# A change to a kernel

A Trainium2 kernel in Tile. Each change is traced through the code before it is run; then its result is given, and at the end why.

## The inputs

From the reference program:

~~~python
D_MODEL = 1024
BATCH = 1
SEQ = 2048
DEPTH = 1
GRID_W = 64
CTX_LEN = 256
D_MIX = D_MODEL
C_CONV = D_MIX // 2
CONV_K = 31
N_HEADS = 8
QK_NOPE = 64
QK_ROPE = 32
V_DIM = 64
Q_LORA = 384
KV_LORA = 256
D_FF = 2816
FFN_K = 3
Q_BLOCK = 128
ROPE_THETA = 10000.0
LN_EPS = 1e-5
ALPHA = (2 * DEPTH) ** 0.25
BETA = (8 * DEPTH) ** -0.25
D_IN = 2 * C_CONV + Q_LORA + KV_LORA + QK_ROPE
SOFTMAX_SCALE = (QK_NOPE + QK_ROPE) ** -0.5
kernel_name = 'hybrid_conformer_mla_convffn_prefix_ctx'
_drawn_inputs = setup_inputs
def setup_inputs(seed: int = 0) -> dict:
    key = jax.random.key(seed)
    ks = jax.random.split(key, 32)
    L = DEPTH
    def nrm(k, shape, s):
        return s * jax.random.normal(k, shape, jnp.float32)
    return {
        'x': nrm(ks[0], (BATCH, SEQ, D_MODEL), 1.0),
        'c': nrm(ks[1], (BATCH, D_MODEL), 1.0),
        'ctx': nrm(ks[2], (BATCH, CTX_LEN, D_MODEL), 1.0),
        'c_ctx': nrm(ks[3], (D_MODEL,), 1.0),
        'w_ada': nrm(ks[4], (L, D_MODEL, 6 * D_MODEL), D_MODEL ** -0.5),
        'b_ada': nrm(ks[5], (L, 6 * D_MODEL), 0.02),
        'w_in': nrm(ks[6], (L, D_MODEL, D_IN), D_MODEL ** -0.5),
        'conv_dw_w': nrm(ks[7], (L, CONV_K, C_CONV), CONV_K ** -0.5),
        'conv_dw_b': nrm(ks[8], (L, C_CONV), 0.02),
        'conv_ln_g': 1.0 + nrm(ks[9], (L, C_CONV), 0.05),
        'conv_ln_b': nrm(ks[10], (L, C_CONV), 0.02),
        'q_norm_g': 1.0 + nrm(ks[11], (L, Q_LORA), 0.05),
        'w_uq': nrm(ks[12], (L, Q_LORA, N_HEADS * (QK_NOPE + QK_ROPE)), Q_LORA ** -0.5),
        'kv_norm_g': 1.0 + nrm(ks[13], (L, KV_LORA), 0.05),
        'w_ukv': nrm(ks[14], (L, KV_LORA, N_HEADS * (QK_NOPE + V_DIM)), KV_LORA ** -0.5),
        'w_o': nrm(ks[15], (L, D_MIX, D_MODEL), BETA * D_MIX ** -0.5),
        'b_o': nrm(ks[16], (L, D_MODEL), 0.02),
        'ln1_g': 1.0 + nrm(ks[17], (L, D_MODEL), 0.05),
        'ln1_b': nrm(ks[18], (L, D_MODEL), 0.02),
        'w_up': nrm(ks[19], (L, D_MODEL, 2 * D_FF), D_MODEL ** -0.5),
        'ffn_dw_w': nrm(ks[20], (L, FFN_K, 2 * D_FF), FFN_K ** -0.5),
        'ffn_dw_b': nrm(ks[21], (L, 2 * D_FF), 0.02),
        'w_down': nrm(ks[22], (L, D_FF, D_MODEL), BETA * D_FF ** -0.5),
        'b_down': nrm(ks[23], (L, D_MODEL), 0.02),
        'ln2_g': 1.0 + nrm(ks[24], (L, D_MODEL), 0.05),
        'ln2_b': nrm(ks[25], (L, D_MODEL), 0.02),
    }
def setup_inputs(seed=0):
    import zlib
    import numpy as np
    out = dict(_drawn_inputs(seed))
    spreads = {}
    factors = {'ctx': 8.0,
     'c_ctx': 3.424,
     'b_ada': 3.515,
     'conv_dw_b': 8.0,
     'conv_ln_g': 7.313,
     'conv_ln_b': 37.085,
     'q_norm_g': 8.0,
     'w_uq': 3.331,
     'kv_norm_g': 8.0,
     'b_o': 5.384,
     'ln1_b': 2.825,
     'ffn_dw_b': 7.625,
     'b_down': 5.432,
     'ln2_b': 2.812}
    for name, (base, spread) in spreads.items():
        noise = np.random.default_rng([zlib.crc32(name.encode()), seed]).standard_normal(out[name].shape)
        drawn = base * np.exp(spread * noise) if base else spread * noise
        out[name] = __import__('jax').numpy.asarray(drawn.astype(out[name].dtype))
    for name, factor in factors.items():
        out[name] = (out[name] * factor).astype(out[name].dtype)
    return out
~~~

## The kernel

This version passes the check below. Parts that the changes do not touch are left out, as marked.

~~~python
import math
from contextlib import ExitStack
import numpy as np
import concourse.bass as bass
import concourse.tile as tile
from concourse import mybir
from concourse.masks import make_identity
from concourse._compat import with_exitstack
F32 = mybir.dt.float32
F32R = mybir.dt.float32r
F16 = mybir.dt.float16
AF = mybir.ActivationFunctionType
ALU = mybir.AluOpType
AX = mybir.AxisListType
PSUM = bass.MemoryType.PSUM
DRAM = bass.MemoryType.DRAM
P = 128
D = 1024
KB = D // P
SEQ = 2048
NT = SEQ // P
CTX = 256
NKEY = CTX + SEQ
# ... lines 24 to 27 left out
NH = 8
QL = 384
KVL = 256
FF = 2816
NF = FF // P
EPS = 1e-5
ALPHA = 2.0 ** 0.25
SCALE = 96.0 ** -0.5
SHIFT = 14.0 * math.log(2.0)
HT = SEQ // 2
HW = HT + 2
US = HW // 3
PC = 256
PC3 = 320
DRS = ((4, 4, 3, 3), (2, 2, 1, 2), (0, 0, 0, 0))
DRQ = (5, 17)
DR = (0, 0, 0, 0, 1, 1, 1)
SUB = 384
HP = 400
# ... lines 47 to 56 stand in the diff
    V, S, G, T = nc.vector, nc.scalar, nc.gpsimd, nc.tensor
    dma = nc.sync.dma_start
    gdma = nc.gpsimd.dma_start
    def pool(es, name, bufs=1, space=None, side=None):
        kw = {"space": space} if space is not None else {}
        if side is not None:
            kw["side"] = side
        if space is None or space == PSUM:
            kw["reuse_waits"] = "tile"
        return es.enter_context(tc.tile_pool(name=name, bufs=bufs, **kw))
    def sub_lo(eng, lo, full, hi):
        eng.tensor_tensor(lo, full, hi.bitcast(F32), op=ALU.subtract)
    def mm3(ps, lh, ll, rh, rl, first, last):
        T.matmul(ps, lhsT=lh, rhs=rh, start=first, stop=False)
        T.matmul(ps, lhsT=lh, rhs=rl, start=False, stop=False)
        T.matmul(ps, lhsT=ll, rhs=rh, start=False, stop=last)
    const = pool(ctx, "const")
    dram = pool(ctx, "dram", space=DRAM)
    ident = const.tile([P, P], F32, name="ident")
    make_identity(nc, ident)
    mhalf = const.tile([P, 8], F32, name="mhalf")
    G.memset(mhalf, -0.5)
    ones = const.tile([P, P], F32, name="ones")
    G.memset(ones, 1.0)
# ... lines 81 to 95 left out
    d_q = dram.tile([NH, P, SEQ], F32, name="d_q")
    d_k = dram.tile([4, P, NKEY], F32, name="d_k")
    d_conv = dram.tile([4, P, SEQ], F32, name="d_conv")
    d_h2 = dram.tile([KB, P, SEQ], F32, name="d_h2")
    d_r2 = dram.tile([SEQ, D], F32, name="d_r2")
    d_attn = dram.tile([SEQ, NH, 64], F32, name="d_attn")
    d_vv = dram.tile([NH, P, NKB, 130], F16, name="d_vv")
    d_vec = dram.tile([2, P, D], F32, name="d_vec")
    d_v = dram.tile([4, P, SEQ], F32, name="d_v")
    d_act = dram.tile([NF, P, SEQ], F32, name="d_act")
    d_res = dram.tile([SEQ, 512], F32, name="d_res")
    def rstd_of(pl, var_ap, n=1):
        r = pl.tile([P, n], F32, tag="rstd", name="rstd", bufs=6)
        V.tensor_scalar(r, var_ap, EPS, None, op0=ALU.add)
        G.tensor_tensor(r, r, mhalf[:, 0:n], op=ALU.pow)
        return r
    def bn(pl, src, nchunk, mv):
        st = pl.tile([P, nchunk, 6], F32, tag="bnst", name="bnst", bufs=4)
        w = 512
        for i in range(nchunk):
            V.bn_stats(st[:, i, :], src[:, i * w:(i + 1) * w])
        V.bn_aggr(mv, st)
    e1 = ExitStack()
    ps1 = pool(e1, "ps1", space=PSUM)
# ... lines 120 to 124 left out
    conv_es = ExitStack()
    cvp = pool(conv_es, "cvp", side="left")
    e2 = ExitStack()
    p1 = pool(e2, "p1", side="right")
    ew = ExitStack()
    pw = pool(ew, "pw", side="left")
# ... lines 131 to 135 left out
    def x_load(n):
        src = t["ctx"][(n - NT) * P:(n - NT + 1) * P, :] if n >= NT else t["x"][n * P:(n + 1) * P, :]
        xts[n] = p1.tile([P, D], F32, tag="xt", name="xt", bufs=3)
        dma(xts[n], src)
    def x_stats(n):
        bn(p1, xts[n], 2, mvx[:, n, :])
        V.tensor_scalar(rst[:, n:n + 1], mvx[:, n, 1:2], EPS, None, op0=ALU.add)
        G.tensor_tensor(rst[:, n:n + 1], rst[:, n:n + 1], mhalf[:, 0:1], op=ALU.pow)
    def x_norm(n):
        V.tensor_scalar(xts[n], xts[n], mvx[:, n, 0:1], rst[:, n:n + 1], op0=ALU.subtract, op1=ALU.mult)
# ... lines 146 to 150 left out
    man1 = ExitStack()
# ... lines 152 to 157 left out
    def mod_rows(c0, ps):
        pt = ptile("padt")
        mrow = p1.tile([2, 512], F32, tag="f", name="mrow", bufs=1)
        S.copy(mrow, ps[0:2, :])
        yield
# ... lines 163 to 165 left out
        V.tensor_tensor(mod[:, b0:b0 + 4, :], pt[:, 0:8].rearrange("p (n two) -> p n two", two=2),
                        bada_col[:, b0:b0 + 4].unsqueeze(2).to_broadcast([P, 4, 2]), op=ALU.add)
        yield
    mr = None
    dacc = [cvp.tile([P, 512], F32, tag="cy", name="dacc", bufs=4) for _ in range(2)]
    for c0 in (0, 512, 1024):
        ps = ptile("pada")
        for k in range(KB):
            w = t2k("wada")
            dma(w, t["w_ada"][k * P:(k + 1) * P, c0:c0 + 512])
            T.matmul(ps[0:2, :], lhsT=s2[:, k, :], rhs=w, start=(k == 0), stop=(k == KB - 1))
            if mr is not None and k == 1:
                next(mr)
                mr = None
            if k % 3 == 2:
                kd = c0 // 512 * 2 + k // 3
                if kd < KB:
                    w = cvp.tile([P, 512], F32, tag="ctm", name="wadad", bufs=2)
                    dma(w, t["w_ada"][kd * P:(kd + 1) * P, 1536:2048])
                    for m in range(2):
                        if kd == 0:
                            V.tensor_scalar(dacc[m], w, s2[:, kd, m:m + 1], None, op0=ALU.mult)
                        else:
                            V.scalar_tensor_tensor(dacc[m], w, s2[:, kd, m:m + 1], dacc[m], op0=ALU.mult, op1=ALU.add)
        mr = mod_rows(c0, ps)
        next(mr)
# ... lines 192 to 196 left out
    for kd in range(6, KB):
        w = cvp.tile([P, 512], F32, tag="ctm", name="wadad", bufs=2)
        dma(w, t["w_ada"][kd * P:(kd + 1) * P, 1536:2048])
        for m in range(2):
            V.scalar_tensor_tensor(dacc[m], w, s2[:, kd, m:m + 1], dacc[m], op0=ALU.mult, op1=ALU.add)
# ... lines 202 to 206 left out
    next(mr)
    V.tensor_tensor(mod[:, 12:16, :], pt[:, 0:8].rearrange("p (n two) -> p n two", two=2),
                    bada_col[:, 12:16].unsqueeze(2).to_broadcast([P, 4, 2]), op=ALU.add)
    V.tensor_scalar(mod[:, 8:16, :], mod[:, 8:16, :], 1.0, None, op0=ALU.add)
    WIN = (("g", CONVC, 512, pw, 0), ("a", 0, 512, pw, 1), ("z2", D + 384, 288, p1, 0), ("z1", D, 384, p1, 1))
    win = {nm: ([], []) for nm, *_ in WIN}
    def w_in_ld():
        for nm, c0, w, pl, alt in WIN:
            for hk in range(2):
                rows = slice(hk * 512, (hk + 1) * 512)
                if alt == 0:
                    stg = cvp.tile([P, 4 * VW], F32, tag="v", name="stg", bufs=2)
                    sv = stg[:, 0:4 * w].rearrange("p (k n) -> p k n", k=4)
                    dma(sv, t["w_in"][rows, c0:c0 + w].rearrange("(k p) n -> p k n", p=P))
# ... lines 221 to 236 left out
    bg = []
    def drip(n):
        for _ in range(n):
            while bg:
                r = next(bg[0], None)
                if r is None:
                    bg.pop(0)
                    continue
                break
    def flush():
        while bg:
            drip(1)
# ... lines 249 to 254 left out
    def ada_bg():
        nxt = ada_ld(0)
        yield 1
        fin = None
        for q in range(8):
            acc = cvp.tile([P, 512], F32, tag="cy", name="macc", bufs=4)
            for hk in range(2):
                w = nxt
                if 2 * q + hk + 1 < 16:
                    nxt = ada_ld(2 * q + hk + 1)
# ... lines 265 to 274 left out
        for _ in range(2):
# ... lines 276 to 304 left out
        for _ in range(4):
# ... lines 306 to 309 left out
        for _ in range(4):
# ... lines 311 to 330 left out
    def conv_bg(groups, cvp, ptile, pc):
        vn = None
        for g in groups:
            need = min(4 * g + 4, NT - 1)
# ... lines 335 to 359 left out
            for tk in range(8):
# ... lines 361 to 379 left out
                if 0 <= i < 4:
# ... lines 381 to 383 left out
                    tok = g * 512 + i * P
# ... lines 385 to 387 left out
    def evac_x(n):
        m = 1 if n >= NT else 0
        f = p1.tile([P, KB, P], F32, tag="f", name="f", bufs=1)
        for k in range(KB):
            S.activation(f[:, k, :], tx[n][k // 4][:, (k % 4) * P:(k % 4 + 1) * P], AF.Identity,
                         scale=mod[:, 8 + k, m:m + 1], bias=mod[:, k, m:m + 1])
# ... lines 394 to 401 left out
    def mm_tok(name, n, w):
        ps = ptile(name)
# ... lines 404 to 467 left out
    for _ in range(4):
# ... lines 469 to 488 left out
    fb = col("ffn_b", 44)
# ... lines 490 to 553 left out
            wqr = [p3w.tile([P, 1024], F32, tag="wq", name="wq", bufs=3) for _ in range(3)]
# ... lines 555 to 632 left out
    def slot(fn=None):
# ... lines 634 to 655 left out
    for _ in range(5):
# ... lines 657 to 735 left out
    NCH, CW = 6, 1152
    ep = ExitStack()
    pso = pool(ep, "pso", space=PSUM)
    pss = pool(ep, "pss", space=PSUM)
    ewp = ExitStack()
    wpa = pool(ewp, "wpa", side="left")
    e4 = ExitStack()
    at = pool(e4, "at", side="left")
# ... lines 744 to 746 left out
    def scores(u):
# ... lines 748 to 753 left out
        for a in range(NCH):
            ps = pss.tile([P, 512], F32, tag="s", name="s", bufs=7)
# ... lines 756 to 762 left out
    def exps(sl, mx):
        ph = at.tile([P, 2, NKEY], F16, tag="ph", name="ph", bufs=PB[1])
        p32s = []
        for hf in range(2):
            p32 = at.tile([P, CW], F32, tag="p32", name="p32", bufs=PB[0])
            for a in range(3):
                S.activation(p32[:, a * SUB:(a + 1) * SUB], sl[hf * 3 + a][:, :SUB], AF.Exp, scale=SCALE,
                             bias=mx[:, NCH + 1:NCH + 2])
# ... lines 771 to 791 left out
        for kb in range(NKB):
# ... lines 793 to 816 left out
    g1b = wpa.tile([P, D], F32, name="g1b")
# ... lines 818 to 821 left out
    def wo_split(k, c, pl, eng):
        w = wst.pop((k, c)) if k < 4 else wraw[k][:, c * 512:(c + 1) * 512]
        sl = slice(c * 512, (c + 1) * 512)
        if c == 0:
            woh[k] = pl.tile([P, D], F32R, name=f"woh{k}")
            wol[k] = pl.tile([P, D], F32R, name=f"wol{k}")
        if k >= 4:
            V.scalar_tensor_tensor(w, w, rv_c[:, k - 4:k - 3], g1b[:, sl], op0=ALU.mult, op1=ALU.mult)
        else:
            V.tensor_tensor(w, w, g1b[:, sl], op=ALU.mult)
        S.copy(woh[k][:, sl], w)
        sub_lo(eng, wol[k][:, sl], w, woh[k][:, sl])
    def conv_split(cf, ch, cl, eng):
        S.copy(ch, cf)
        sub_lo(eng, cl, cf, ch)
    ys = {}
    def y_conv(tt, ch, cl):
        ys[tt] = [pss.tile([P, 512], F32, tag="s", name="y", bufs=7) for _ in range(2)]
        for c in range(2):
            sl = slice(c * 512, (c + 1) * 512)
            for k in range(4):
                mm3(ys[tt][c], ch[:, k, :], cl[:, k, :], woh[k][:, sl], wol[k][:, sl], k == 0, False)
    def y_attn(tt, ah, al):
        for c in range(2):
            sl = slice(c * 512, (c + 1) * 512)
            for k in range(4):
                mm3(ys[tt][c], ah[:, k, :], al[:, k, :], woh[4 + k][:, sl], wol[4 + k][:, sl], False, k == 3)
# ... lines 849 to 851 left out
    st, ex, pts = {}, {}, {}
# ... lines 853 to 856 left out
    for u in range(NU + LAG + 1):
        h, qt = divmod(u, NT)
        if u < NU:
            if h + 1 < NH and 1 <= qt <= KC:
                kl.append(k_load(h + 1, qt - 1, d_k))
            if h == 0 and KC + 1 <= qt <= 2 * KC:
                kl.append(k_load(1, qt - KC - 1, None))
            if qt % 4 == 0 and u + 4 < NU:
                ql_ = q_load(*divmod(u // 4 + 1, 4))
# ... lines 866 to 868 left out
            if u == WU - 2:
                dma(g1b, d_vec[0])
            if WU <= u < WU + 32 and u % 4 == 0:
                wo_ld((u - WU) // 8, (u - WU) // 4 % 2, wpa, 1)
            if u in (NU - 6, NU - 4):
                tt = (u - NU + 6) // 2
                early[tt] = atk.tile([P, 4, P], F32, tag="qst", name="cf", bufs=1)
                dma(early[tt], d_conv[:, :, tt * P:(tt + 1) * P].rearrange("j p n -> p j n"))
            if u >= NU - 12 and u % 3 == 0 and len(wraw) < 4:
# ... lines 878 to 880 left out
                wraw[k] = rw[:, (k % 2) * D:(k % 2 + 1) * D]
                dma(wraw[k], t["w_o"][k * P:(k + 1) * P, :])
            st = scores(u)
        if u - 1 in ex:
            pts[u - 1] = splits(*ex.pop(u - 1))
        w = u - LAG
        if u == NU:
            e4.close()
            e5 = ExitStack()
            wpb = pool(e5, "wpb", side="left")
        if u in (NU, NU + 2):
            y_conv((u - NU) // 2, *early[(u - NU) // 2])
        if w in pts:
            po = values(w, pts.pop(w))
        if w >= 1 and w % 4 == 0:
            combine(w - 1)
        if u < NU:
            ph, p32s = exps(*st)
# ... lines 899 to 902 left out
            if qt >= 2 and kl:
                k_split(*kl.pop(0))
            if qt % 4 == 1 and u + 4 < NU:
                qs_[u // 4 + 1] = q_split(ql_)
            if WU <= u < WU + 32 and u % 4 == 2:
                wo_split((u - WU) // 8, (u - WU) // 4 % 2, wpa, G)
            if u in (NU - 5, NU - 3):
# ... lines 910 to 912 left out
                conv_split(early[tt], e_hl[:, 0, tt], e_hl[:, 1, tt], G)
                early[tt] = (e_hl[:, 0, tt], e_hl[:, 1, tt])
        elif w < NU:
            evac(w, po)
            wo_split(4 + u - NU, 0, wpb, V)
            wo_split(4 + u - NU, 1, wpb, G)
    e4k.close()
    ec3 = ExitStack()
    c3p = pool(ec3, "c3p", side="right")
    xr, cfs, ats, ach, chs, nrm = {}, {}, {}, {}, {}, {}
    def w5_ldx(tt):
        xr[tt] = wpb.tile([P, D], F32, tag="x", name="x", bufs=3)
        dma(xr[tt], t["x"][tt * P:(tt + 1) * P, :])
    def w5_ld(tt):
        ats[tt] = wpb.tile([P, 384], F32, tag="at_", name="at_", bufs=2)
        dma(ats[tt], d_attn[tt * P:(tt + 1) * P, 0:6, :].rearrange("p h d -> p (h d)"))
    def w5_ldc(tt):
        cfs[tt] = wpb.tile([P, 4, P], F32, tag="cf", name="cf", bufs=2)
        dma(cfs[tt], d_conv[:, :, tt * P:(tt + 1) * P].rearrange("j p n -> p j n"))
    def w5_x(tt):
        S.activation(xr[tt], xr[tt], AF.Identity, scale=stats_m[:, tt, 0:1], bias=stats_m[:, tt, 1:2])
        G.tensor_tensor(xr[tt], xr[tt], g1b, op=ALU.add)
    def w5_conv(tt):
        h = wpb.tile([P, 4, P], F32R, tag="ch", name="ch", bufs=2)
        l = wpb.tile([P, 4, P], F32R, tag="cl", name="cl", bufs=2)
        conv_split(cfs.pop(tt), h, l, G)
        chs[tt] = (h, l)
    def w5_atr(tt):
        p = pso.tile([P, 512], F32, tag="o", name="otr", bufs=1)
        for j in range(4):
            T.transpose(p[:, j * P:(j + 1) * P], ats[tt][:, j * P:(j + 1) * P] if j < 3 else oh7[:, tt, :], ident)
        return p
    def w5_at(tt, p):
        h = wpb.tile([P, 4, P], F32R, tag="ah", name="ah", bufs=2)
        l = wpb.tile([P, 4, P], F32R, tag="al", name="al", bufs=2)
        pv = p.rearrange("p (j n) -> p j n", j=4)
        S.copy(h, pv)
        V.tensor_tensor(l, pv, h.bitcast(F32), op=ALU.subtract)
        ach[tt] = (h, l)
    def w5_res(tt):
        x = xr[tt]
        st_ = wpb.tile([P, 2, 6], F32, tag="bnst", name="bnst", bufs=2)
        mv = wpb.tile([P, 2], F32, tag="mv", name="mv", bufs=2)
        for c in range(2):
            sl = slice(c * 512, (c + 1) * 512)
            V.tensor_tensor(x[:, sl], ys[tt][c], x[:, sl], op=ALU.add)
            V.bn_stats(st_[:, c, :], x[:, sl])
        V.bn_aggr(mv, st_)
        ys.pop(tt)
        r = rstd_of(wpb, mv[:, 1:2])
        nb = wpb.tile([P, 1], F32, tag="nb", name="nb", bufs=2)
        V.scalar_tensor_tensor(nb, mv[:, 0:1], -1.0, r, op0=ALU.mult, op1=ALU.mult)
        nrm[tt] = (r, nb)
    def w5_norm(tt):
        x = xr[tt]
        r, nb = nrm.pop(tt)
        S.activation(x, x, AF.Identity, scale=r, bias=nb)
        dma(d_r2[tt * P:(tt + 1) * P, :], x)
    def w5_htr(tt):
        ps = []
        for hf in range(2):
            p = pss.tile([P, 512], F32, tag="s", name="htr", bufs=7)
            for j in range(4):
                k = hf * 4 + j
                T.transpose(p[:, j * P:(j + 1) * P], xr[tt][:, k * P:(k + 1) * P], ident)
            ps.append(p)
        return ps
    def w5_h2(tt, ps):
        h2 = wpb.tile([P, KB, P], F32, tag="h2", name="h2", bufs=1)
        for k in range(KB):
# ... lines 983 to 1101 stand in the diff
            r[nm] = w_tile(nm)
            dma(r[nm], t["w_up"][blk, :, kb * 4:kb * 4 + 4, :])
        return r
    def w_sum(r, j):
        if j == 0:
            r["s1"] = w_tile("s1")
            V.tensor_tensor(r["s1"], r["a21"], r["a22"], op=ALU.add)
        elif j == 1:
            r["s2"] = w_tile("s2")
            V.tensor_tensor(r["s2"], r["s1"], r["a11"], op=ALU.subtract)
        elif j == 2:
            r["s3"] = w_tile("s3")
            V.tensor_tensor(r["s3"], r["a11"], r["a21"], op=ALU.subtract)
        elif j == 3:
            r["s4"] = w_tile("s4")
# ... lines 1117 to 1124 stand in the diff
    def prod(j, half, wp_, ps):
        wh, wl = wp_
        hh, hl = hop[half, OPS[j]]
        for k in range(4):
            for n, (lw, rx) in enumerate(((wh, hh), (wh, hl), (wl, hh))):
                for s_ in range(2):
                    T.matmul(ps[:, s_, :HB], lhsT=lw[:, k, :], rhs=rx[:, k, s_ * HB:(s_ + 1) * HB],
                             start=(k == 0 and n == 0), stop=(k == 3 and n == 2))
    def cps(nm):
        return ps6.tile([P, 2, 512], F32, tag="c", name=nm, bufs=4)
    def pv_(ps):
        return ps[:, :, :HB]
    def v2(ap):
        return ap.rearrange("p (s n) -> p s n", s=2)
    def eu(nm):
        return fx.tile([P, HC], F32, tag=nm, name=nm, bufs=1)
    def conv3(half, blk, c, y):
        o = 1 if half == 0 else HT - (SEQ + 1 - 2 * HC)
        S.activation(y, c[:, o:o + HT], AF.Identity, scale=fw[:, blk, 1:2], bias=fb[:, blk:blk + 1])
        a = 1 if half == 0 else 0
# ... lines 1145 to 1178 stand in the diff
            if j == 0:
                S.copy(v2(e1t), pv_(ps))
            else:
                V.tensor_tensor(v2(adds[j][0]), pv_(ps), v2(adds[j][1]), op=ALU.add)
            if j == 4:
# ... lines 1184 to 1200 stand in the diff
                yt["b"] = fx.tile([P, HT], F32, tag="yb", name="yb", bufs=1)
                conv3(half, NF + f, cb, yt["b"])
            def f1():
                yt["a"] = fx.tile([P, HT], F32, tag="ya", name="ya", bufs=2)
                conv3(half, f, ca, yt["a"])
            def f2():
                S.activation(yt["a"], yt["a"], AF.Silu)
            def f3():
                V.tensor_tensor(yt["a"], yt["a"], yt["b"], op=ALU.mult)
                dma(d_act[f, :, half * HT:(half + 1) * HT], yt["a"])
            return [f0, f1, f2, f3]
        tail = fin()
    for fn in tail:
# ... lines 1214 to 1292 stand in the diff
    def acc_mk(tt):
# ... lines 1294 to 1344 stand in the diff
def _tables():
    tok = np.arange(SEQ)
    inv = np.power(np.float32(10000.0), -np.arange(8, dtype=np.float32) / np.float32(8.0)).astype(np.float32)
    row = (tok // 64).astype(np.float32)
    colm = (tok % 64).astype(np.float32)
    ang = np.concatenate([row[:, None] * inv, colm[:, None] * inv], axis=-1)
    cs, sn = np.cos(ang), np.sin(ang)
    rot = np.stack([cs, sn], axis=1).reshape(NT, P, 2, 16).transpose(1, 0, 2, 3)
    one = np.ones((64, SEQ), np.float32)
    rope = np.concatenate([cs.T, cs.T, sn.T, sn.T], axis=0)
    qtab = np.stack([np.concatenate([one, rope]), np.concatenate([rope, one])])
    return np.ascontiguousarray(rot, dtype=np.float32), np.ascontiguousarray(qtab, dtype=np.float32)
def arrays_of(inputs):
    f = {k: np.asarray(v) for k, v in inputs.items()}
    a = {}
    a["x"] = f["x"].reshape(SEQ, D)
    a["ctx"] = f["ctx"].reshape(CTX, D)
    a["c_cols"] = np.stack([f["c"].reshape(KB, P), f["c_ctx"].reshape(KB, P)], axis=-1).transpose(1, 0, 2)
    a["w_ada"] = f["w_ada"][0]
    a["b_ada"] = _cols(f["b_ada"], 48)
    a["b_ada_row"] = f["b_ada"].reshape(6 * D)
# ... lines 1366 to 1381 left out
    a["b_o"] = f["b_o"].reshape(D)
    a["ln1_g"] = _cols(f["ln1_g"], KB)
    a["ln1_b"] = _cols(f["ln1_b"], KB)
    a["ln1_g_row"] = f["ln1_g"].reshape(D)
    a["ln1_b_row"] = f["ln1_b"].reshape(D)
    a["w_up"] = f["w_up"][0].reshape(KB, P, 2 * NF, P).transpose(2, 1, 0, 3)
    a["ffn_w"] = f["ffn_dw_w"][0].reshape(3, 2 * NF, P).transpose(2, 1, 0)
    a["ffn_b"] = _cols(f["ffn_dw_b"], 2 * NF)
    a["w_down"] = f["w_down"][0]
    a["b_down"] = f["b_down"].reshape(D)
    a["ln2_g"] = f["ln2_g"].reshape(D)
    a["ln2_b"] = f["ln2_b"].reshape(D)
    a["rot"], a["qtab"] = _tables()
    return {k: np.ascontiguousarray(v) for k, v in a.items()}
def kernel(**inputs):
# ... lines 1397 to 1402 left out
    out = nc.dram_tensor("out_0", (SEQ, D), F32, kind="ExternalOutput").ap()
# ... lines 1404 to 1406 left out
    return np.asarray(r.results[0]["out_0"]).reshape(1, SEQ, D)
~~~

## The check

Each version is built for the chip and then run in the instruction-level simulator with its race detector on. The run must end, and the outputs must be finite and agree with the reference within bounds. A version can fail by a data race, a semaphore race, a deadlock, NaN or inf, wrong values, a read of memory that it has not written, or a refusal by the build. The simulator fills memory that was never written with NaN and refuses most reads of bytes that still belong to an earlier tile. Tile gives a tile its slot at its first write; tiles of one tag take their slots in the order in which the code first writes them, while other ready work may be reordered; a deadlock over slots is found when the kernel is built.

## Change 1, to the kernel above

~~~diff
--- before.py
+++ after.py
@@ -47,10 +47,13 @@
 PB = (4, 4, 3)
 KN = (640, 832, 4)
 LFB = 4
-WQB = 11
+WQB = 9
 RNG = 6
+FRB = 6
+ACG = (2, 4, 5)
 W5C = 11
 W5D = (2, 2, 0)
+W5E = (1, 1, 2)
 @with_exitstack
 def layer(ctx, tc, t, out):
     nc = tc.nc
@@ -983,119 +986,72 @@
             S.activation(h2[:, k, :], ps[k // 4][:, (k % 4) * P:(k % 4 + 1) * P], AF.Identity, scale=G_c[:, k:k + 1], bias=B_c[:, k:k + 1])
         dma(d_h2[:, :, tt * P:(tt + 1) * P].rearrange("k p n -> p k n"), h2)
         xr.pop(tt)
-    bg.append(conv_bg((3,), c3p, lambda nm: pss.tile([P, 512], F32, tag="s", name=nm, bufs=7), PC3))
-    w5_ld(0)
-    bos = [wpb.tile([P, 512], F32, tag="cf", name="bo", bufs=2) for _ in range(2)]
-    for c in range(2):
-        dma(bos[c], t["b_o"][c * 512:(c + 1) * 512].partition_broadcast(P))
-    w5_ldx(0)
-    w5_ld(1)
-    for c in range(2):
-        G.tensor_tensor(g1b[:, c * 512:(c + 1) * 512], g1b[:, c * 512:(c + 1) * 512], bos[c], op=ALU.mult)
-    w5_at(0, w5_atr(0))
-    w5_x(0)
-    nc_ = 2
-    for tt in range(NT + 1):
-        if tt == W5C:
-            flush()
-            ec3.close()
-        while nc_ < NT and nc_ <= tt + 2 and (nc_ < 12 or tt >= W5C):
-            w5_ldc(nc_)
-            nc_ += 1
-        if tt + 1 < NT:
-            w5_ldx(tt + 1)
-        if tt + 2 < NT:
-            w5_ld(tt + 2)
-        if 2 <= tt < NT:
-            y_conv(tt, *chs.pop(tt))
-        if tt >= 1:
-            w5_res(tt - 1)
-        if 2 <= tt + 1 < NT:
-            w5_conv(tt + 1)
-        if tt >= 1:
-            w5_norm(tt - 1)
-        if tt + 1 < NT:
-            w5_x(tt + 1)
-        drip(W5D[0])
-        if tt + 1 < NT:
-            ap_ = w5_atr(tt + 1)
-        if tt < NT:
-            y_attn(tt, *ach.pop(tt))
-        drip(W5D[1])
-        if tt + 1 < NT:
-            w5_at(tt + 1, ap_)
-        if tt >= 1:
-            hp_ = w5_htr(tt - 1)
-        if tt >= 1:
-            w5_h2(tt - 1, hp_)
-        drip(W5D[2])
-    e5.close()
-    ewp.close()
-    ep.close()
-    e6 = ExitStack()
-    fu = pool(e6, "fu", side="right")
-    e7 = ExitStack()
-    fx = pool(e7, "fx", side="right")
-    ps6 = pool(e7, "ps6", space=PSUM)
     HC = 516
     HB = HC // 2
     NPR = 7
     OPS = ("b11", "t2", "b21", "t3", "t1", "t4", "b22")
     hop = {}
     def f_tile(nm):
-        return fx.tile([P, HC], F32, tag="f", name=nm, bufs=8)
+        return fr.tile([P, HC], F32, tag="f", name=nm, bufs=FRB)
+    def h_tile(i, nm):
+        pl = fr if i < 2 else fh
+        return (pl.tile([P, 4, HC], F32R, tag=f"hh{i}", name=nm + "h", bufs=1),
+                pl.tile([P, 4, HC], F32R, tag=f"hl{i}", name=nm + "l", bufs=1))
+    NEED = {"b11": ((0, 0),), "t2": ((0, 0), (0, 1), (1, 1)), "b21": ((1, 0),), "t3": ((0, 1), (1, 1)),
+            "t1": ((0, 0), (0, 1)), "t4": ((0, 0), (0, 1), (1, 0), (1, 1)), "b22": ((1, 1),)}
     def fill(half, which):
+        need = [q for q in ((0, 1), (1, 1), (0, 0), (1, 0)) if any(q in NEED[o] for o in which)]
+        def load(kk):
+            b = {}
+            for kb, nb in need:
+                f = f_tile("fb")
+                r0 = nb * HC + (-1 if half == 0 else SEQ + 1 - 2 * HC)
+                r1 = r0 + HC
+                a0, a1 = max(r0, 0), min(r1, SEQ)
+                if a0 > r0:
+                    G.memset(f[:, 0:a0 - r0], 0.0)
+                if a1 < r1:
+                    G.memset(f[:, HC - (r1 - a1):], 0.0)
+                dma(f[:, a0 - r0:a1 - r0], d_h2[kb * 4 + kk, :, a0:a1])
+                b[kb, nb] = f
+            return b
+        b = load(0)
+        yield
         for o in which:
-            i = OPS.index(o)
-            hop[half, o] = (fu.tile([P, 4, HC], F32R, tag=f"hh{i}", name="hh", bufs=1),
-                            fu.tile([P, 4, HC], F32R, tag=f"hl{i}", name="hl", bufs=1))
+            hop[half, o] = h_tile(OPS.index(o), "o")
+        def put(o, src, eng):
+            hh, hl = hop[half, o]
+            S.copy(hh[:, kk, :], src)
+            sub_lo(eng, hl[:, kk, :], src, hh[:, kk, :])
         for kk in range(4):
-            b = {}
-            for kb in range(2):
-                for nb in range(2):
-                    f = f_tile(f"b{kb}{nb}")
-                    r0 = nb * HC + (-1 if half == 0 else SEQ + 1 - 2 * HC)
-                    r1 = r0 + HC
-                    a0, a1 = max(r0, 0), min(r1, SEQ)
-                    if a0 > r0:
-                        G.memset(f[:, 0:a0 - r0], 0.0)
-                    if a1 < r1:
-                        G.memset(f[:, HC - (r1 - a1):], 0.0)
-                    dma(f[:, a0 - r0:a1 - r0], d_h2[kb * 4 + kk, :, a0:a1])
-                    b[kb, nb] = f
-                yield
-            src = {"b11": b[0, 0], "b21": b[1, 0], "b22": b[1, 1]}
-            def put(o, eng):
-                hh, hl = hop[half, o]
-                S.copy(hh[:, kk, :], src[o])
-                sub_lo(eng, hl[:, kk, :], src[o], hh[:, kk, :])
             if "b11" in which:
-                put("b11", V)
-                put("b21", G)
-            else:
-                put("b22", G)
+                put("b11", b[0, 0], G)
+            if "b21" in which:
+                put("b21", b[1, 0], G)
+            if "b22" in which:
+                put("b22", b[1, 1], G)
+            if "t3" in which:
+                t3 = f_tile("t3")
+                V.tensor_tensor(t3, b[1, 1], b[0, 1], op=ALU.subtract)
+            if "t2" in which or "t1" in which:
+                V.tensor_tensor(b[0, 1], b[0, 1], b[0, 0], op=ALU.subtract)
+                V.tensor_tensor(b[1, 1], b[1, 1], b[0, 1], op=ALU.subtract)
+            if "t4" in which:
+                V.tensor_tensor(b[1, 0], b[1, 0], b[1, 1], op=ALU.subtract)
+            if "t1" in which:
+                put("t1", b[0, 1], V)
+                put("t4", b[1, 0], V)
+            if "t2" in which:
+                put("t2", b[1, 1], V)
+            if "t3" in which:
+                put("t3", t3, V)
+            if kk < 3:
+                b = load(kk + 1)
             yield
-            if "t3" in which:
-                src["t3"] = f_tile("t3")
-                G.tensor_tensor(src["t3"], b[1, 1], b[0, 1], op=ALU.subtract)
-            V.tensor_tensor(b[0, 1], b[0, 1], b[0, 0], op=ALU.subtract)
-            src["t1"] = b[0, 1]
-            V.tensor_tensor(b[1, 1], b[1, 1], b[0, 1], op=ALU.subtract)
-            src["t2"] = b[1, 1]
-            yield
-            if "t2" in which:
-                put("t2", V)
-                put("t3", V)
-            else:
-                put("t1", V)
-                V.tensor_tensor(b[1, 0], b[1, 0], b[1, 1], op=ALU.subtract)
-                src["t4"] = b[1, 0]
-                put("t4", V)
-            yield
-    raws, wsp = {}, {}
+    raws, wsp, fills = {}, {}, []
     WOP = ("a11", "s2", "a12", "s3", "s1", "a22", "s4")
     def w_tile(nm):
-        return fu.tile([P, 4, P], F32, tag="wq", name=nm, bufs=WQB)
+        return fr.tile([P, 4, P], F32, tag="wq", name=nm, bufs=WQB)
     def w_ld(f):
         r = {}
         for nm, blk, kb in (("a11", f, 0), ("a21", NF + f, 0), ("a22", NF + f, 1), ("a12", f, 1)):
@@ -1117,8 +1073,8 @@
             V.tensor_tensor(r["s4"], r["a12"], r["s2"], op=ALU.subtract)
     def w_split(r, j):
         w = r[WOP[j]]
-        h = fx.tile([P, 4, P], F32R, tag="wuh", name="wuh", bufs=RNG)
-        l = fx.tile([P, 4, P], F32R, tag="wul", name="wul", bufs=RNG)
+        h = fr.tile([P, 4, P], F32R, tag="wuh", name="wuh", bufs=RNG)
+        l = fr.tile([P, 4, P], F32R, tag="wul", name="wul", bufs=RNG)
         S.copy(h, w)
         sub_lo(G, l, w, h)
         return h, l
@@ -1145,34 +1101,139 @@
         V.scalar_tensor_tensor(y[:, a:], c[:, o - 1 + a:o - 1 + HT], fw[:, blk, 0:1], y[:, a:], op0=ALU.mult, op1=ALU.add)
         z = HT - 1 if half == 1 else HT
         V.scalar_tensor_tensor(y[:, :z], c[:, o + 1:o + 1 + z], fw[:, blk, 2:3], y[:, :z], op0=ALU.mult, op1=ALU.add)
+    def first_prep():
+        for _ in fill(0, ("b11", "t2")):
+            yield 1
+        raws[0] = w_ld(0)
+        yield 1
+        for j in range(4):
+            w_sum(raws[0], j)
+        for j in range(RNG):
+            wsp[0, j] = w_split(raws[0], j)
+            yield 1
+        fills.append(fill(0, ("b21", "t3")))
+        next(fills[0])
+        yield 1
+    bg.append(conv_bg((3,), c3p, lambda nm: pss.tile([P, 512], F32, tag="s", name=nm, bufs=7), PC3))
+    w5_ld(0)
+    bos = [wpb.tile([P, 512], F32, tag="cf", name="bo", bufs=2) for _ in range(2)]
+    for c in range(2):
+        dma(bos[c], t["b_o"][c * 512:(c + 1) * 512].partition_broadcast(P))
+    w5_ldx(0)
+    w5_ld(1)
+    for c in range(2):
+        G.tensor_tensor(g1b[:, c * 512:(c + 1) * 512], g1b[:, c * 512:(c + 1) * 512], bos[c], op=ALU.mult)
+    w5_at(0, w5_atr(0))
+    w5_x(0)
+    nc_ = 2
+    for tt in range(NT + 1):
+        w5d = W5D if tt <= W5C else W5E
+        if tt == W5C:
+            flush()
+            ec3.close()
+            e6 = ExitStack()
+            fr = pool(e6, "fr", side="right")
+        if tt == W5C + 1:
+            bg.append(first_prep())
+        while nc_ < NT and nc_ <= tt + 2 and (nc_ < 12 or tt >= W5C):
+            w5_ldc(nc_)
+            nc_ += 1
+        if tt + 1 < NT:
+            w5_ldx(tt + 1)
+        if tt + 2 < NT:
+            w5_ld(tt + 2)
+        if 2 <= tt < NT:
+            y_conv(tt, *chs.pop(tt))
+        if tt >= 1:
+            w5_res(tt - 1)
+        if 2 <= tt + 1 < NT:
+            w5_conv(tt + 1)
+        if tt >= 1:
+            w5_norm(tt - 1)
+        if tt + 1 < NT:
+            w5_x(tt + 1)
+        drip(w5d[0])
+        if tt + 1 < NT:
+            ap_ = w5_atr(tt + 1)
+        if tt < NT:
+            y_attn(tt, *ach.pop(tt))
+        drip(w5d[1])
+        if tt + 1 < NT:
+            w5_at(tt + 1, ap_)
+        if tt >= 1:
+            hp_ = w5_htr(tt - 1)
+        if tt >= 1:
+            w5_h2(tt - 1, hp_)
+        drip(w5d[2])
+    e5.close()
+    ewp.close()
+    ep.close()
+    flush()
+    e9 = ExitStack()
+    fh = pool(e9, "fh", side="left")
+    ps6 = pool(e9, "ps6", space=PSUM)
+    e7 = ExitStack()
+    fx = pool(e7, "fx", side="left")
     prs = [(half, f) for half in range(2) for f in range(NF)]
-    bgf = []
     def fstep(n=1):
         for _ in range(n):
-            while bgf:
-                if next(bgf[0], 1) is None:
+            while fills:
+                if next(fills[0], 1) is None:
                     break
-                bgf.pop(0)
-    for _ in fill(0, OPS[:4]):
-        pass
-    raws[0] = w_ld(0)
-    for j in range(4):
-        w_sum(raws[0], j)
-    for j in range(RNG):
-        wsp[0, j] = w_split(raws[0], j)
-    for _ in fill(0, OPS[4:]):
-        pass
+                fills.pop(0)
+    fills.append(fill(0, ("t1", "t4", "b22")))
+    NGR = 6
+    NUD = 2 * NT
+    gran = {}
+    def g_ld(i):
+        u, g = divmod(i, NGR)
+        nb = min(4, NF - g * 4)
+        a = w_tile("act")
+        tok = (u % NT) * P
+        dma(a[:, 0:nb, :], d_act[g * 4:g * 4 + nb, :, tok:tok + P].rearrange("f p n -> p f n"))
+        gran[i] = a
+    def g_split(i):
+        nb = min(4, NF - (i % NGR) * 4)
+        a = gran.pop(i)
+        h = fr.tile([P, 4, P], F32R, tag="wuh", name="ah", bufs=RNG)
+        l = fr.tile([P, 4, P], F32R, tag="wul", name="al", bufs=RNG)
+        S.copy(h[:, 0:nb, :], a[:, 0:nb, :])
+        sub_lo(V if i % 3 or i >= NT * NGR else G, l[:, 0:nb, :], a[:, 0:nb, :], h[:, 0:nb, :])
+        gran[i] = (h, l)
+    wdt, wdr = {}, {}
+    def wd_ld(dh, g):
+        wdr[dh, g] = []
+        for f in range(g * 4, min(g * 4 + 4, NF)):
+            w = f_tile("wd")[:, 0:512]
+            dma(w, t["w_down"][f * P:(f + 1) * P, dh * 512:(dh + 1) * 512])
+            wdr[dh, g].append(w)
+    def wd_prep(dh, g):
+        hh, hl = h_tile((dh * 6 + g) % 7, "wd")
+        for kk, w in enumerate(wdr.pop((dh, g))):
+            S.copy(hh[:, kk, :512], w)
+            sub_lo(G if kk % 2 else V, hl[:, kk, :512], w, hh[:, kk, :512])
+        wdt[dh, g] = (hh, hl)
+    LU = len(prs) * NPR
+    fstep(4)
     tail = []
     for p, (half, f) in enumerate(prs):
-        nxt = p + 1 < len(prs)
-        if nxt:
+        last = p + 1 == len(prs)
+        if not last:
             raws[p + 1] = w_ld(prs[p + 1][1])
+        else:
+            wd_ld(0, 0)
+            for i in range(3):
+                g_ld(i)
         ca = fx.tile([P, 2 * HC], F32, tag="ca", name="ca", bufs=1)
         cb = fx.tile([P, 2 * HC], F32, tag="cb", name="cb", bufs=1)
         e1t, u2, u3, u4 = eu("e1"), eu("u2"), eu("u3"), eu("u4")
         adds = ((None, None), (u2, e1t), (ca[:, 0:HC], e1t), (u3, u2), (cb[:, HC:], u3), (cb[:, 0:HC], u3), (ca[:, HC:], u4))
         todo_ = tail
         tail = []
+        if f == NF - 1 and half == 0:
+            fills.append(fill(1, OPS[:4]))
+            fills.append(fill(1, OPS[4:]))
+            fstep()
         for j in range(NPR):
             ps = cps("prod")
             prod(j, half, wsp.pop((p, j)), ps)
@@ -1184,17 +1245,22 @@
                 V.tensor_tensor(v2(u4), pv_(ps), v2(u2), op=ALU.add)
             if todo_:
                 todo_.pop(0)()
-            if nxt and j < 4:
+            if not last and j < 4:
                 w_sum(raws[p + 1], j)
-            pj = divmod(p * NPR + j + RNG, NPR)
-            if pj[0] in raws:
-                wsp[pj] = w_split(raws[pj[0]], pj[1])
-            fstep()
+            i = p * NPR + j + RNG
+            if i < LU:
+                wsp[divmod(i, NPR)] = w_split(raws[i // NPR], i % NPR)
+            else:
+                g_split(i - LU)
+            if last and j < 6:
+                wd_prep(0, j)
+                if j < 5:
+                    wd_ld(0, j + 1)
+            if last:
+                g_ld(j + 3)
+            if fills and (p == 0 or half == 1 or j >= 3):
+                fstep(2 if p in (0, NF) and j < 2 else 1)
         raws.pop(p)
-        if f == NF - 1 and half == 0:
-            bgf.append(fill(1, OPS[:4]))
-            bgf.append(fill(1, OPS[4:]))
-            fstep(100)
         def fin(half=half, f=f, ca=ca, cb=cb):
             yt = {}
             def f0():
@@ -1214,79 +1280,57 @@
         fn()
     e7.close()
     e8 = ExitStack()
-    fd = pool(e8, "fd", side="right")
-    ps7 = pool(e8, "ps7", space=PSUM)
+    fd = pool(e8, "fd", side="left")
     rows = {}
-    for nm in ("ag", "ab", "l2g", "l2b"):
+    for nm in ("g2", "ag", "ab", "l2g", "l2b"):
         rows[nm] = fd.tile([P, D], F32, name=nm)
-    g2r = fd.tile([P, D], F32, tag="acc", name="g2r", bufs=3)
-    bdr = fd.tile([P, D], F32, tag="acc", name="bdr", bufs=3)
-    dma(g2r, d_vec[1])
-    dma(bdr, t["b_down"].partition_broadcast(P))
-    dma(rows["ag"], t["ln1_g_row"].partition_broadcast(P))
-    dma(rows["ab"], t["ln1_b_row"].partition_broadcast(P))
-    dma(rows["l2g"], t["ln2_g"].partition_broadcast(P))
-    dma(rows["l2b"], t["ln2_b"].partition_broadcast(P))
-    G.tensor_tensor(bdr, bdr, g2r, op=ALU.mult)
-    V.tensor_scalar(rows["ag"], rows["ag"], ALPHA, None, op0=ALU.mult)
-    V.scalar_tensor_tensor(rows["ab"], rows["ab"], ALPHA, bdr, op0=ALU.mult, op1=ALU.add)
-    wdt = {}
-    g2h = {}
-    def wd_prep(dh):
-        c = slice(dh * 512, (dh + 1) * 512)
-        g2h[dh] = fd.tile([P, 512], F32, tag="g2h", name="g2h", bufs=1)
-        dma(g2h[dh], d_vec[1, :, c])
-        for g in range(6):
-            i = (dh * 6 + g) % 7
-            hh = fu.tile([P, 4, HC], F32R, tag=f"hh{i}", name="wdh", bufs=1)
-            hl = fu.tile([P, 4, HC], F32R, tag=f"hl{i}", name="wdl", bufs=1)
-            for kk in range(4):
-                f = g * 4 + kk
-                if f >= NF:
-                    break
-                w = w_tile("wd").rearrange("p a b -> p (a b)")
-                dma(w, t["w_down"][f * P:(f + 1) * P, c])
-                V.tensor_tensor(w, w, g2h[dh], op=ALU.mult)
-                S.copy(hh[:, kk, :512], w)
-                sub_lo(G if kk % 2 else V, hl[:, kk, :512], w, hh[:, kk, :512])
-                wdt[dh, f] = (hh[:, kk, :512], hl[:, kk, :512])
-                yield
-    NFH = NF // 2
-    acts, afs = {}, {}
-    def act_ld(u, c):
-        tt = u % NT
-        a = fd.tile([P, NFH, P], F32, tag="af", name="af", bufs=2)
-        dma(a, d_act[c * NFH:(c + 1) * NFH, :, tt * P:(tt + 1) * P].rearrange("f p n -> p f n"))
-        afs[u, c] = a
-    def act_split(u, c):
-        a = afs.pop((u, c))
-        h = fd.tile([P, NFH, P], F32R, tag="ah", name="ah", bufs=2)
-        l = fd.tile([P, NFH, P], F32R, tag="al", name="al", bufs=2)
-        S.copy(h, a)
-        sub_lo(V, l, a, h)
-        acts[u, c] = (h, l)
+    accs = {}
+    def acc_t():
+        return fd.tile([P, D], F32, tag="acc", name="acc", bufs=3)
+    def res_t():
+        return fd.tile([P, 512], F32, tag="res", name="res", bufs=2)
+    def d_rows():
+        dma(rows["g2"], d_vec[1])
+        yield
+        bdr = acc_t()
+        dma(bdr, t["b_down"].partition_broadcast(P))
+        dma(rows["ag"], t["ln1_g_row"].partition_broadcast(P))
+        dma(rows["ab"], t["ln1_b_row"].partition_broadcast(P))
+        dma(rows["l2g"], t["ln2_g"].partition_broadcast(P))
+        dma(rows["l2b"], t["ln2_b"].partition_broadcast(P))
+        yield
+        G.tensor_tensor(bdr, bdr, rows["g2"], op=ALU.mult)
+        V.tensor_scalar(rows["ag"], rows["ag"], ALPHA, None, op0=ALU.mult)
+        V.scalar_tensor_tensor(rows["ab"], rows["ab"], ALPHA, bdr, op0=ALU.mult, op1=ALU.add)
+        yield
     def d_fin(u, ps):
         dh, tt = divmod(u, NT)
         if dh == 0:
-            o = fd.tile([P, 512], F32, tag="res", name="res", bufs=2)
-            S.copy(o, ps)
+            o = res_t()
+            V.tensor_tensor(o, ps, rows["g2"][:, 0:512], op=ALU.mult)
             dma(d_res[tt * P:(tt + 1) * P, :], o)
             return
-        acc, res = accs.pop(tt)
-        V.tensor_tensor(acc[:, 512:], ps, acc[:, 512:], op=ALU.add)
+        acc, y, st = accs.pop(tt)
+        V.tensor_tensor(y, ps, rows["g2"][:, 512:], op=ALU.mult)
+        V.tensor_tensor(acc[:, 512:], acc[:, 512:], y, op=ALU.add)
+        V.bn_stats(st[:, 1, :], acc[:, 512:])
+        nq = 2 if tt == NT - 1 else 1
         mv = fd.tile([P, 2], F32, tag="mv", name="mv", bufs=2)
-        bn(fd, acc, 2, mv)
+        V.bn_aggr(mv, st)
         r = rstd_of(fd, mv[:, 1:2])
         nb = fd.tile([P, 1], F32, tag="nb", name="nb", bufs=2)
         V.scalar_tensor_tensor(nb, mv[:, 0:1], -1.0, r, op0=ALU.mult, op1=ALU.mult)
-        S.activation(acc, acc, AF.Identity, scale=r, bias=nb)
-        V.tensor_tensor(acc, acc, rows["l2g"], op=ALU.mult)
-        (V if tt == NT - 1 else G).tensor_tensor(acc, acc, rows["l2b"], op=ALU.add)
-        dma(out[tt * P:(tt + 1) * P, :], acc)
-    accs = {}
+        for q in range(nq):
+            c = slice(q * D // nq, (q + 1) * D // nq)
+            S.activation(acc[:, c], acc[:, c], AF.Identity, scale=r, bias=nb)
+            V.tensor_tensor(acc[:, c], acc[:, c], rows["l2g"][:, c], op=ALU.mult)
+            (V if nq > 1 else G).tensor_tensor(acc[:, c], acc[:, c], rows["l2b"][:, c], op=ALU.add)
+            if nq > 1:
+                dma(out[tt * P:(tt + 1) * P, c], acc[:, c])
+        douts.append((tt, acc))
+    douts = []
     def acc_ld(tt):
-        acc = fd.tile([P, D], F32, tag="acc", name="acc", bufs=3)
-        res = fd.tile([P, 512], F32, tag="res", name="res", bufs=2)
+        acc, res = acc_t(), res_t()
         dma(acc, d_r2[tt * P:(tt + 1) * P, :])
         dma(res, d_res[tt * P:(tt + 1) * P, :])
         accs[tt] = (acc, res)
@@ -1294,51 +1338,59 @@
         acc, res = accs[tt]
         G.tensor_tensor(acc, acc, rows["ag"], op=ALU.mult)
         G.tensor_tensor(acc, acc, rows["ab"], op=ALU.add)
+    def acc_st(tt):
+        acc, res = accs[tt]
         V.tensor_tensor(acc[:, 0:512], acc[:, 0:512], res, op=ALU.add)
-    NUD = 2 * NT
-    for c in range(2):
-        act_ld(0, c)
-    wp0 = wd_prep(0)
-    for _ in range(4):
-        next(wp0)
-    act_split(0, 0)
-    for _ in range(4):
-        next(wp0)
-    act_split(0, 1)
-    for _ in wp0:
-        pass
-    wp1 = None
+        st = fd.tile([P, 2, 6], F32, tag="bnst", name="bnst", bufs=2)
+        V.bn_stats(st[:, 0, :], acc[:, 0:512])
+        accs[tt] = (acc, res, st)
+    dr_ = d_rows()
+    next(dr_)
     pend = None
     for u in range(NUD):
         dh, tt = divmod(u, NT)
-        if u == NT - 1:
-            wp1 = wd_prep(1)
-            for _ in range(4):
-                next(wp1)
-        if dh == 1:
-            acc_ld(tt)
-        ps = ps7.tile([P, 512], F32, tag="d", name="d", bufs=8)
-        for c in range(2):
-            if u + 1 < NUD:
-                act_ld(u + 1, c)
-            ah, al = acts.pop((u, c))
-            for i in range(NFH):
-                f = c * NFH + i
-                mm3(ps, ah[:, i, :], al[:, i, :], *wdt[dh, f], f == 0, f == NF - 1)
-            if c == 0 and pend is not None:
+        nt_ = u + 1 - NT
+        ps = cps("down")[:, 0, :]
+        for g in range(NGR):
+            i = u * NGR + g
+            nb = min(4, NF - g * 4)
+            ah, al = gran.pop(i)
+            hh, hl = wdt[dh, g]
+            for kk in range(nb):
+                mm3(ps, ah[:, kk, :], al[:, kk, :], hh[:, kk, :512], hl[:, kk, :512], g == 0 and kk == 0, g == NGR - 1 and kk == nb - 1)
+            if i + RNG < NUD * NGR:
+                g_split(i + RNG)
+            if i + NPR + 3 < NUD * NGR:
+                g_ld(i + NPR + 3)
+            if g == 1 and pend is not None:
                 d_fin(*pend)
                 pend = None
-            if u + 1 < NUD:
-                act_split(u + 1, c)
-        if dh == 1:
-            acc_mk(tt)
+            if g == 2 and u < 3:
+                next(dr_, None)
+            if 0 <= nt_ < NT:
+                if g == ACG[0]:
+                    acc_ld(nt_)
+                if g == ACG[1]:
+                    acc_mk(nt_)
+            if g == ACG[2] and douts:
+                tt_, acc_ = douts.pop()
+                dma(out[tt_ * P:(tt_ + 1) * P, :], acc_)
+            if dh == 1 and g == 3:
+                acc_st(tt)
+            if u == NT - 1:
+                if g == 0:
+                    wd_ld(1, 0)
+                    wd_prep(1, 0)
+                    wd_ld(1, 1)
+                elif g < 6:
+                    wd_prep(1, g)
+                    if g < 5:
+                        wd_ld(1, g + 1)
         pend = (u, ps)
-        if u == NT - 1:
-            for _ in wp1:
-                pass
     d_fin(*pend)
     man1.close()
     e8.close()
+    e9.close()
     e6.close()
 def _cols(a, n):
     return np.ascontiguousarray(np.reshape(a, (n, P)).T)
~~~

### Trace

1. The hunks, in order. (a) Constants: `WQB` 11→9; `FRB`, `ACG`, `W5E` new. (b) The w5 loop moves down; `f_tile`, `w_tile` and h/l tags 0-1 go to pool `fr`, tags 2-6 to `fh`; `fill` prefetches and loads only what `NEED` names. (c) `w_split` uses `fr`. (d) `first_prep` runs as a background generator in w5 at tt≥12; `fr` opens at tt=11; `fh`, `ps6`, `fx` open after w5. (e) The up-product loop gets new `fstep` timing, and its last trip prefetches granules of `d_act` and w_down. (f) The down phase: `ps6` tag "c", granules in tags wq/wuh/wul, g2 applied after the product, split statistics and delayed output DMAs.

2. Names. `first_prep` reads `fr`, `raws`, `wsp`, `fills`. `raws, wsp, fills = {}, {}, []` stands before the w5 loop. `fr` is bound at tt==11 and `bg.append(first_prep())` comes at tt==12. `fh` is first touched by `h_tile` with i≥2; does that happen before it opens? In `first_prep` only `("b11","t2")` allocates (indices 0, 1). The second fill gets one `next`, which ends at the `yield` before `h_tile`. `flush()` precedes `fh`, so the b21/t3 tiles come later, at `fstep(4)`. Closed.

3. Does the early fill read unwritten d_h2? Half 0 reads rows up to 2*516-1 = 1031, that is token tiles 0-8. `w5_h2(tt - 1)` at tt=11 has issued tile 10. All rows were issued earlier in the code, and Tile tracks the DRAM tile. Row -1 and row 2048 are covered by the memsets: for half 1, nb=1, r0=1533, r1=2049 and column 515 is set. Closed.

4. The `fill` algebra. For `b11,t2`: need = (0,1),(1,1),(0,0); t2 = b11q-(b01-b00), as before. For `b21,t3`: t3 = b[1,1]-b[0,1] with neither modified. For `t1,t4,b22`: b22 is put before `b[1,1]` is overwritten, and t4 = b[1,0]-t2. For `OPS[:4]` all four blocks load, and t3 is computed before the in-place subtractions. The operands are the same as before the change.

5. Slots of tag "f", 6. The widest case is four blocks plus t3 = 5, then `load(kk + 1)` wants 4 more, after every read of the first set in code order. The waits point backwards only, so there is no cycle.

6. Are operands ready before their products? p=0: `fstep(4)` does kk=0..3 of b21/t3. At j=0 the two steps exhaust that fill, load(0) of the third, then kk0; j=1 gives kk1, kk2; j=2 gives kk3. prod(4) comes at j=4. Good.
   p=21: one `fstep()` before the loop loads only; at j=3 the h tiles 0-3 are rewritten, after prod(3) has been issued. Tags 0-3 (bufs=1) are then free of half 0. j=3..6 do kk0..3, so prod(0) of p=22 finds all. At p=22, j=0: load and kk0 of tags 4-6, after prod(6) of p=21; j=1: kk1, kk2; j=2: kk3; before prod(4). Closed.

7. Tag "wq", 9 slots. At the start of p only s4 of p is unsplit (RNG 6 ahead), so 1+4 loads, then s1 makes 6, and s4 is split in the same j=0. s2..s4 bring the total to at most 8. The first set is 8. Nine suffice.

8. Last trip p=43: `LU`=308, i=307+j. At j=0 the weight (43,6) is split; j=1..6 split granules 0..5. `g_ld` covers 0,1,2, then j+3, up to 9. In the down loop granule i is used, i+6 split, i+10 loaded: 6 and 10 at i=0. At the end, 185+6=191 is the last split and 181+10=191 the last load; i<192 holds. wuh/wul stay 6 deep, each split following a consumption. Granules of g=5 have nb=2, and both `h[:, 0:nb]` and the matmul loop stop at 2.
   Do 0-9 read d_act still unwritten? They are tokens 0-255, half 0, all written by p=22. Half 1's last `tail` is issued before the down loop, whose first half-1 granule is 48. Closed.

9. w_down tiles. `wd_prep(0,j)` takes tag j after prod(j) of the last trip, the last reader. dh=1 uses (6+g)%7 = 6,0,1,2,3,4 at u=15: tag 6 last read by prod(6); tag g-1 last read by granule g-1 of u=15. Each `wd_ld` (at most 4 of 6 "f" slots) follows its predecessor's prep. `[:, kk, :512]` is both written and read; g=5 writes 2 rows and reads 2. Good.

10. PSUM: tag "c" is [P,2,512] fp32, two banks, 4 bufs, 8 banks, after `ep.close()`. `cps("down")[:, 0, :]` is one bank with a single group: start at g=0,kk=0, stop at g=5,kk=1. The Trainium skill's PSUM page makes a group's first matmul clear the bits of that bank; no second group shares it. `tensor_tensor(o, ps, rows["g2"]...)` has one PSUM input, which that page allows.

11. Values of the down phase: (a·w)·g2 replaces a·(w·g2), columns 0:512 and 512: of `rows["g2"]`, both `d_vec[1]`. `ab` still adds b_down·g2. `d_rows` finishes at u=1, g=2; the first `acc_mk` is u=15, g=4. `d_res` of tile 0 is written at u=1, read at u=15; tile 15 is written at u=16, read at u=30.

12. Slots there. acc, 3: at u the load of tt+1 needs the slot of tt-2, whose output DMA was issued at u-1, g=5. res, 2: `y` is the res tile, live until u+1, g=1; the load at g=2 follows `d_fin` of tt-1, so two live. st, 2: written half 0 at g=3 and half 1 in `d_fin`, before `bn_aggr`. Outputs: tile 14 leaves at u=31, g=5; tile 15 leaves inside `d_fin` in two halves; the leftover `douts` entry has already been stored.

13. Space. Up phase before: fu 138112 + fx 69888 = 208000 B. New up phase: fr 12384+33024+18432+24576 = 88416, fh 82560, fx 28800: 199776. New down phase: 170976 + fd 36864 = 207840, plus about 144 B of small tiles: 207984. With rounding to 32 B per tile it is near 208384 against 208192 before, so some 200 B of slack decide. During w5, fr stands beside wpb (about 72.7 KB) and wpa (at least 36.9 KB), about 198 KB plus tiles on omitted lines (`wo_ld`, `oh7`) and the constants. The total cannot be formed, and nothing printed exceeds the roughly 208 KiB that the SBUF page of the Trainium skill gives.

14. Pool order: left is wpa, wpb closed, then fh, fx, closed, fd; right is c3p closed, then fr. `e8`, `e9`, `e6` close innermost first per side. What `man1` holds is on omitted lines; it was closed ahead of e8 before the change as well, which alone proves nothing.

15. Weighing: no stale, unready or misplaced operand was found. The riskiest new access is the half-1 rewrite of tags 0-3 during p=21, closed by `j >= 3` in the `fstep` condition after prod(3). The remaining risk is a refusal over space in w5 or the down phase. The forecast is a pass.

Verdict before the run: it passes the check (chance of passing: 83 in 100).

### Result

The version passed the check.

## Why change 1 passed

A near version deadlocked:

~~~text
DeadlockException: Deadlock detected!
Tile res_33171 (needed by I-33172, InstTensorTensor from kernel.py::1310) is waiting for a slot of tag 'res' (without tag= or offset=, a tile's tag is its name) of pool 'fd' (bufs=2); all of that tag's slots are held by res_32938, res_33150.
If the tiles on a line above must be live at the same time, raise bufs= for their tag or give some of them another tag.
  line 1456, in kernel: with tile.TileContext(nc) as tc:
~~~

From that version to this one:

~~~diff
--- before.py
+++ after.py
@@ -51,5 +51,5 @@
 RNG = 6
 FRB = 6
-ACG = (0, 3, 4)
+ACG = (2, 4, 5)
 W5C = 11
 W5D = (2, 2, 0)
~~~

The easiest break is the handover between halves, where tag "res" (`bufs=2`) serves both `o = res_t()` in `d_fin` and the residual loads of `acc_ld`. A loaded residual stays live until its own `d_fin`, one trip after its products.

With `ACG = (2, 4, 5)`, the load at u=15 comes at g=2, after `d_fin(14)` at g=1. At u=16, g=1, `d_fin(15)` takes the other slot for `o`, whose DMA to `d_res` frees it; only at g=2 does `acc_ld(1)` ask. Later each load follows the `d_fin` that ends the older residual. Two slots suffice.

With `ACG = (0, 3, 4)`, `acc_ld(0)` at u=15 and `acc_ld(1)` at u=16 both run at g=0, before `d_fin(15)`. A third tile is then needed, while the two holders end only in `d_fin(16)` and `d_fin(17)`, later in the code.

The message fits: `res_33171` is needed by an `InstTensorTensor`, and a residual's first write is a DMA, so it is an `o`. Before `d_fin(15)` at most one residual has been loaded at any request for an `o`, and an earlier `o` is freed by its own DMA. So it is the `o` of `d_fin(15)`, and `res_32938` and `res_33150` are the two residuals. Why the scheduler could not run `d_fin(16)` first is not printed.

The rule, from the message: no more tiles of a tag may be live than `bufs`.

On a chip. No chip run of this version is shown, and a pass in the simulator leaves that open.

The trace in hindsight. The forecast was right. Step 12 decided it: "the load at g=2 follows `d_fin` of tt-1, so two live" is the order that the near version breaks. It counted residuals only and did not write out u=16, where the `o` of `d_fin(15)` shares the tag; the count there is also two.

No step's conclusion proved false here. One number in step 3 is off by one: 1031 is the exclusive end `r1`, and the last row read is 1030, still in tile 8. The byte sums, granule indices and fill steps recount as written.

Steps 13 and 14 rested partly on left-out lines, and step 13's 32-byte rounding was assumed. The pass settles both doubts for the build: the space fits and the pool order is accepted.

To carry over. When a change moves a prefetch within a pipelined loop, count the live tiles of its tag at the trip where one phase hands over to the next, including other users of that tag, and compare with `bufs`.
